# A change to a kernel

A Trainium2 kernel in raw Bass. Each change is traced through the code before it is run; then its result is given, and at the end why.

## The inputs

From the reference program:

~~~python
D_MODEL = 1024
BATCH = 1
SEQ = 256
DEPTH = 2
GRID_W = 64
RMS_EPS = 1e-6
LB_FLOOR = 1e-12
MASK_VALUE = -1e30
A_DK = 128
A_DV = A_DK
A_WIDTH = D_MODEL // 2
A_HEADS = A_WIDTH // A_DK
HGRN_CHUNK = 32
B_DH = 64
B_WIDTH = D_MODEL - A_WIDTH
B_HEADS = B_WIDTH // B_DH
NA_KR = 8
NA_KC = 16
C_CONFIGS = ((128, 1), (512, 4), (2048, 16))
C_GROUPS = len(C_CONFIGS)
C_DH = 64
C_WIDTH = D_MODEL // 2
C_HPG = C_WIDTH // C_DH
ATTN_BLOCK = 128
POOL_WINDOWS = (2, 4, 8, 16)
POOL_CH = D_MODEL - C_WIDTH
POOL_GC = POOL_CH // len(POOL_WINDOWS)
D_FF = ((8 * D_MODEL // 3 + 255) // 256) * 256
FFN_CONV = 3
EVEN_IN = 5 * A_WIDTH + 3 * B_WIDTH
ODD_IN = 3 * C_GROUPS * C_WIDTH + POOL_CH
MIX_W = D_MODEL
N_EVEN = (DEPTH + 1) // 2
N_ODD = DEPTH // 2
kernel_name = 'hybrid_hgrn2_natten_dilated_pool_encoder'
F32 = jnp.float32
_drawn_inputs = setup_inputs
def setup_inputs(seed: int = 0) -> dict:
    key = jax.random.key(seed)
    ks = jax.random.split(key, 20)
    nrm = lambda k, shape, s=1.0: s * jax.random.normal(k, shape, F32)
    return {
        'x': nrm(ks[0], (BATCH, SEQ, D_MODEL)),
        'c': nrm(ks[1], (BATCH, D_MODEL)),
        'ada_w': nrm(ks[2], (DEPTH, D_MODEL, 6 * D_MODEL), 0.5 * D_MODEL ** -0.5),
        'ada_b': nrm(ks[3], (DEPTH, 6 * D_MODEL), 0.02),
        'norm_mix_g': 1.0 + nrm(ks[4], (DEPTH, D_MODEL), 0.1),
        'norm_ffn_g': 1.0 + nrm(ks[5], (DEPTH, D_MODEL), 0.1),
        'even_w_in': nrm(ks[6], (N_EVEN, D_MODEL, EVEN_IN), D_MODEL ** -0.5),
        'even_w_out': nrm(ks[7], (N_EVEN, MIX_W, D_MODEL), MIX_W ** -0.5),
        'hgrn_lb_logits': nrm(ks[8], (N_EVEN, A_WIDTH)),
        'hgrn_norm_g': 1.0 + nrm(ks[9], (N_EVEN, A_DV), 0.1),
        'na_rpb': nrm(ks[10], (N_EVEN, B_HEADS, 2 * NA_KR - 1, 2 * NA_KC - 1), 0.1),
        'odd_w_in': nrm(ks[11], (N_ODD, D_MODEL, ODD_IN), D_MODEL ** -0.5),
        'odd_w_out': nrm(ks[12], (N_ODD, MIX_W, D_MODEL), MIX_W ** -0.5),
        'pool_w': nrm(ks[13], (N_ODD, len(POOL_WINDOWS), POOL_GC, POOL_GC), POOL_GC ** -0.5),
        'pool_scale': 1.0 + nrm(ks[14], (N_ODD, POOL_CH), 0.1),
        'ffn_w_up': nrm(ks[15], (DEPTH, D_MODEL, 2 * D_FF), D_MODEL ** -0.5),
        'ffn_conv_w': nrm(ks[16], (DEPTH, FFN_CONV, D_FF), FFN_CONV ** -0.5),
        'ffn_conv_b': nrm(ks[17], (DEPTH, D_FF), 0.02),
        'ffn_w_down': nrm(ks[18], (DEPTH, D_FF, D_MODEL), D_FF ** -0.5),
        'final_norm_g': 1.0 + nrm(ks[19], (D_MODEL,), 0.1),
    }
def setup_inputs(seed=0):
    import zlib
    import numpy as np
    out = dict(_drawn_inputs(seed))
    spreads = {}
    factors = {'hgrn_norm_g': 3.635, 'na_rpb': 8.0, 'pool_scale': 3.041, 'ffn_conv_b': 8.0}
    for name, (base, spread) in spreads.items():
        noise = np.random.default_rng([zlib.crc32(name.encode()), seed]).standard_normal(out[name].shape)
        drawn = base * np.exp(spread * noise) if base else spread * noise
        out[name] = __import__('jax').numpy.asarray(drawn.astype(out[name].dtype))
    for name, factor in factors.items():
        out[name] = (out[name] * factor).astype(out[name].dtype)
    return out
~~~

## The kernel

This version passes the check below. Parts that the changes do not touch are left out, as marked.

~~~python
from contextlib import ExitStack
from functools import partial
import numpy as np
import concourse.bass as bass
from concourse import mybir
ALU = mybir.AluOpType
ACT = mybir.ActivationFunctionType
AX_X = mybir.AxisListType.X
F32 = mybir.dt.float32
F32R = mybir.dt.float32r
I32 = mybir.dt.int32
P = 128
D = 1024
T = 256
KT = D // P
TT = T // P
# ... lines 17 to 21 left out
GRID_W, NA_KR, NA_KC = 64, 8, 16
NA_HEADS, DH = 8, 64
A_HEADS = 4
# ... lines 25 to 28 left out
UNIT = 2048
RAW = 4
# ... lines 31 to 37 stand in the diff
BESIDE_ENDS = 11
LATE_TILES = (1, 2, 1, 2, 1, 2, 1, 2, 1, 1, 1, 1, 1, 1, 1, 1, 1, 1, 1, 1)
LAST_TILES = tuple(range(4, 20, 2))
LEVELS = (1, 2, 4, 8, 16, 32, 64, 128)
GLA_STEPS = 1 + len(LEVELS)
GLA_DONE = 2 * GLA_STEPS - 1
SB = 64
SMALL = 1 + LEVELS.index(SB)
STEPS = 16
RES = 4
ROW = T + 2 * T // RES
C_ID, C_MEAN, C_EPS = 0, 128, 256
C_PICK = C_EPS + 1
C_HMEAN = C_PICK + 63
C_NAT = C_HMEAN + P
C_LVL = C_NAT + GRID_W
C_FLIP = C_LVL + (SMALL - 1) * SB
C_DIST = C_FLIP + P
C_INV = C_DIST + TT * ROW
C_ALL = C_INV + 4 * T
V_C, V_ADAB = 0, 8
# ... lines 59 to 67 stand in the diff
    a = np.zeros((P, C_ALL), np.float32)
    p = np.arange(P)
# ... lines 70 to 86 left out
    first = np.clip(c - NA_KC // 2, 0, GRID_W - NA_KC)
# ... lines 88 to 99 left out
def encoder(nc, x, c, ada_w, ada_b, norm_mix_g, norm_ffn_g, even_w_in, even_w_out, hgrn_lb_logits, hgrn_norm_g,
            na_rpb, odd_w_in, odd_w_out, pool_w, pool_scale, ffn_w_up, ffn_conv_w, ffn_conv_b, ffn_w_down,
            final_norm_g, consts_in, out):
    with ExitStack() as ctx:
# ... lines 104 to 113 left out
        def sem(name):
            return ctx.enter_context(nc.semaphore(name))
        w_raw = sb("w_raw", [P, RAW, UNIT])
        at_w = place[0]
        w_hi = sb("w_hi", [P, SPLIT, UNIT], F32R)
        w_lo = sb("w_lo", [P, SPLIT, UNIT], F32R)
        ada_raw = sb("ada_raw", [P, 2, 1024])
        mod_acc = sb("mod_acc", [P, 4096])
        xT = sb("xT", [P, KT, T])
        work = sb("work", [P, KT, T])
        consts = sb("consts", [P, C_ALL])
        vecs = sb("vecs", [P, V_ALL])
        cact = sb("cact", [P, KT])
        mods = sb("mods", [P, 2, 48])
# ... lines 128 to 136 left out
        h_hi = sb("h_hi", [P, KT, T], F32R)
        h_lo = sb("h_lo", [P, KT, T], F32R)
        arena = place[0]
        assert arena + 69 * 1024 <= nc.sbuf_usable_end, (arena, nc.sbuf_usable_end)
        K = 1024
# ... lines 142 to 153 left out
        ns = at("ns", [P, 4, T], F32, arena + 44 * K)
        npt = at("npt", [P, 2, TT * P], F32, arena + 48 * K)
        ntok = at("ntok", [P, 2, P], F32, arena + 50 * K)
        diag = at("diag", [P, A_HEADS * TT, SB], F32, arena + 20 * K)
        att = at("att", [P, A_HEADS, TT, T], F32, arena + 32 * K)
        qk = at("qk", [P, 4, A_HEADS * T], F32, arena + 52 * K)
        own_k = at("own_k", [P, A_HEADS * T], F32, h_at + 4 * K)[:]
        o_sq = at("o_sq", [P, A_HEADS * T], F32, arena + 44 * K)[:]
# ... lines 162 to 185 left out
        acc = ctx.enter_context(nc.psum_tensor("acc", [P, 2, 512], F32))
        big = ctx.enter_context(nc.psum_tensor("big", [P, 4, 512], F32))
        aux = ctx.enter_context(nc.psum_tensor("aux", [P, 2, 512], F32))
        diag_banks = [aux[:, 0], aux[:, 1], acc[:, 0], acc[:, 1]]
# ... lines 190 to 203 left out
        s_hi, s_lo, w_used = sem("s_hi"), sem("s_lo"), sem("w_used")
        ada_landed = [sem(f"ada_landed{i}") for i in range(2)]
        rest_landed = [sem(f"rest_landed{i}") for i in range(2)]
        late_landed = [sem(f"late_landed{i}") for i in range(4)]
        last_landed = [sem(f"last_landed{i}") for i in range(2)]
        ada_used, acc_zeroed, mod_summed, mod_ready = sem("ada_used"), sem("acc_zeroed"), sem("mod_summed"), sem("mod_ready")
        rows_turned, vecs_ready, x_turned, x_ready, cact_ready = (
            sem("rows_turned"), sem("vecs_ready"), sem("x_turned"), sem("x_ready"), sem("cact_ready"))
        gain_ready, norm_sq, norm_sum, rstd_ready, norm_mul, h_hi_ready, h_lo_ready = (
            sem("gain_ready"), sem("norm_sq"), sem("norm_sum"), sem("rstd_ready"), sem("norm_mul"), sem("h_hi_ready"),
            sem("h_lo_ready"))
        rms_ready, gla_rms = sem("rms_ready"), sem("gla_rms")
        sq_added, half_used, sq_summed, fin_ready = sem("sq_added"), sem("half_used"), sem("sq_summed"), sem("fin_ready")
        z_evicted, x_updated, dve_chain = sem("z_evicted"), sem("x_updated"), sem("dve_chain")
# ... lines 218 to 224 left out
        lb_diff, lb_exp, lb_ready, gate_act, gates_ready, gla_done, diag_taken, att_copied, att_ready = (
            sem("lb_diff"), sem("lb_exp"), sem("lb_ready"), sem("gate_act"), sem("gates_ready"),
            sem("gla_done"), sem("diag_taken"),
            sem("att_copied"), sem("att_ready"))
        gla_out, gla_sq, gla_mean, gla_normed = sem("gla_out"), sem("gla_sq"), sem("gla_mean"), sem("gla_normed")
        own_ready, gla_grown = sem("own_ready"), sem("gla_grown")
        down_summed, mod_gathered, mod_kept = sem("down_summed"), sem("mod_gathered"), sem("mod_kept")
        pool_step, pool_mixed, pool_taken = sem("pool_step"), sem("pool_mixed"), sem("pool_taken")
        y_turned, y_copied = sem("y_turned"), [[sem(f"y_copied{t}{half}") for half in (0, 1)] for t in range(TT)]
        def stream(eng, first, count, unroll, step):
            trips = count // unroll
            if trips > 1:
                with eng.Fori(0, trips) as i:
                    for j in range(unroll):
                        step(i, first + j)
            elif trips == 1:
                for j in range(unroll):
                    step(0, first + j)
            for j in range(trips * unroll, count):
                step(0, first + j)
# ... lines 245 to 255 left out
        def _(sp):
# ... lines 257 to 300 left out
            sp.dma_start(consts[:, C_HMEAN:C_DIST], consts_in[:, C_HMEAN:C_DIST]).then_inc(s_const, 16)
            rpb_rows = 2 * NA_KC - 1
            for rr in (0, 1):
                first = (NA_KR - 1 - 2 - rr) * rpb_rows + NA_KC - 1 - (GRID_W - 1)
                src = bass.AP(na_rpb.tensor, na_rpb.offset + first,
                              [[1, GRID_W], [(2 * NA_KR - 1) * rpb_rows, NA_HEADS], [1, RPB_RUN]])
                sp.dma_start(nflip[rr * GRID_W:(rr + 1) * GRID_W, :, 0:RPB_RUN], src).then_inc(s_bias, 16)
# ... lines 308 to 316 stand in the diff
            sp.dma_start(poolw[:], pool_w[0].rearrange("g c d -> c g d")).then_inc(s_odd, 16)
            up(0, UP0)
            down(0, DN0)
            def late_tile(j):
                k, q, slot = j // 3, j % 3, late_slot[j]
                sp.wait_ge(ada_used, ADA3 + max([0] + [i + 1 for i in range(j) if late_slot[i] == slot]))
                sp.dma_start(late_home[slot], ada_w[1, k * P:(k + 1) * P, 2048 + q * 1024:3072 + q * 1024]).then_inc(
# ... lines 324 to 343 left out
            sp.wait_ge(s_out, 16 * 2 * TT)
        @block.gpsimd
        def _(pool):
            def tile_in(l, k, q, slot, i2, t2):
                pool.wait_ge(ada_used, i2 * 2 + 2 * t2 + slot - 1)
                src = ada_w[l].rearrange("(k p) n -> k p n", p=P)[bass.ds(k, 1), :, q:q + 1024]
                pool.dma_start(ada_raw[:, slot, :], src.rearrange("k p n -> p (k n)")).then_inc(ada_landed[slot], 16)
            def head(l, base):
                tile_in(l, 0, 0, 0, 0, base // 2)
                tile_in(l, 0, 1024, 1, 0, base // 2)
# ... lines 354 to 363 stand in the diff
                ins.then_inc(pool_step, 1)
# ... lines 365 to 371 stand in the diff
                f = tot[0].rearrange("p (d n) -> p d n", d=2)[:, :, h * T:(h + 1) * T]
                ins = pool.tensor_scalar(f, f, lbt[:, 5, h:h + 1], lbt[:, 4, h:h + 1], ALU.mult, ALU.add)
            link(ins)
            pool.wait_ge(gate_act, 5)
            for h in range(A_HEADS):
                cols = slice(h * T, (h + 1) * T)
# ... lines 378 to 382 left out
            pool.tensor_tensor(own_k, qk[:, 0, :], qk[:, 3, :], ALU.add).then_inc(own_ready, 1)
# ... lines 384 to 389 stand in the diff
                    if k > 1:
                        pool.wait_ge(sq_summed, base + k - 1)
                    pool.tensor_tensor(squared[idx][:, 0, :], squared[idx][:, 0, :], squared[idx][:, k, :],
                                       ALU.add).then_inc(sq_summed, 1)
# ... lines 394 to 396 left out
            pool.wait_ge(ada_used, ADA3 + 12)
# ... lines 398 to 419 left out
        def _(act):
            def split_hi(i, n, parts=(0, 1)):
                if isinstance(i, int) and n >= UNITS:
                    return
                if not isinstance(i, int) or n >= SPLIT:
                    act.wait_ge(w_used, i * 4 + n - SPLIT + 1)
                act.wait_ge(w_landed[n % RAW], (i + n // RAW + 1) * 32)
                for half in parts:
                    part = slice(half * UNIT // 2, (half + 1) * UNIT // 2)
                    nc.scalar.activation(w_hi[:, n % SPLIT, part], w_raw[:, n % RAW, part], ACT.Copy).then_inc(s_hi, 1)
# ... lines 430 to 461 left out
            def in_step(first, zbuf, scale):
                def step(i, n):
                    act.wait_ge(w_used, i * 4 + n + 1)
                    to = zbuf[:, bass.ds(i * 4 + (n - first), 1), :].rearrange("p u n -> p (u n)")
                    nc.scalar.activation(to, acc[:, (n - first) % 2, :], ACT.Copy, scale=scale).then_inc(z_evicted, 1)
                    if isinstance(i, int) and n + SPLIT in (EO, EO + 1):
                        return
                    split_hi(i, n + SPLIT)
                return step
# ... lines 471 to 485 left out
            def attend(base, scores, kept, tokens, placed, beside=lambda s: None):
                width = scores.shape[2]
                for s in range(STEPS + 7):
                    if s < STEPS:
                        act.wait_ge(shifted, base + s + 1)
                        nc.scalar.activation(scores[:, s % 4, :], scores[:, s % 4, :], ACT.Exp,
                                             bias=stat[:, s % 4, 1:2], accum_out=stat[:, s % 4, 2:3]).then_inc(exp_done, 1)
                    if 0 <= s - 2 < STEPS:
                        r = s - 2
                        act.wait_ge(turned, base + r + 1)
                        if r >= 2:
                            act.wait_ge(attended, base + r - 1)
                        nc.scalar.activation(kept[:, r % 2, :], aux[:, r % 2, 0:width], ACT.Copy).then_inc(probs_kept, 1)
                    if s >= 7 and (s - 6) % 2:
                        j = (s - 6) // 2
# ... lines 501 to 528 stand in the diff
                        split_hi(0, n + SPLIT)
                    if n < first + N_EO - 1:
                        k = 2 * (n - first)
                        act.wait_ge(x_updated, KT * (idx - 1) + k + 2)
                        nc.scalar.activation(squared[idx][:, k:k + 2, :], xT[:, k:k + 2, :], ACT.Square).then_inc(norm_sq, 2)
# ... lines 534 to 640 left out
        def _(dve):
# ... lines 642 to 646 left out
            def split_lo(i, n, parts=(0, 1)):
                if isinstance(i, int) and n >= UNITS:
                    return
                for half in parts:
                    part = slice(half * UNIT // 2, (half + 1) * UNIT // 2)
# ... lines 652 to 661 stand in the diff
                                         op0=ALU.mult, op1=ALU.add).then_inc(ada_used, 1)
            def keep_mods(e, count, bank):
                dve.wait_ge(mod_gathered, e + 1)
# ... lines 665 to 673 stand in the diff
                                         in1=vecs[:, v:v + KT], op0=ALU.add, op1=ALU.mult).then_inc(gain_ready, 1)
            def reciprocal_rms(idx):
# ... lines 676 to 695 left out
            def mixed_lo(value, part):
                dve.wait_ge(h_hi_ready, value)
                dve.tensor_tensor(h_lo[:, part, :], work[:, part, :], h_hi[:, part, :].bitcast(F32),
                                  ALU.subtract).then_inc(h_lo_ready, 1)
            dve.wait_ge(cact_ready, 1)
            sums = mod_acc[:, 0:2048]
            for k in range(KT):
# ... lines 703 to 705 left out
                else:
                    dve.wait_ge(ada_used, k)
                    dve.scalar_tensor_tensor(out=sums, in0=ada_first[k], scalar=cact[:, k:k + 1], in1=sums,
                                             op0=ALU.mult, op1=ALU.add).then_inc(ada_used, 1)
# ... lines 710 to 712 left out
            take_mods(0, 0, 0, 16, aux[:, 1])
            make_gain(0, 0, 8, V_NMIX)
            norm(0, mods[:, 0, 0:8])
            split_lo(0, 1)
# ... lines 717 to 743 stand in the diff
            link(dve.tensor_tensor(lbt[:, 0, :], lbt[:, 3, :], lbt[:, 3, :], ALU.subtract))
            dve.tensor_scalar(lbt[:, 4, :], lbt[:, 0, :], LB_FLOOR, None, ALU.max)
            dve.tensor_scalar(lbt[:, 5, :], lbt[:, 0, :], -1.0, 1.0, ALU.mult, ALU.add).then_inc(lb_ready, 1)
            def attend(base, scores, tok, shift, beside=lambda s: None):
# ... lines 748 to 767 left out
            def nat_shift(s, h, t):
                e = 2 - 2 * t
                return dve.scalar_tensor_tensor(out=ns[:, s % 4, :], in0=big[:, s % 3, 0:T], scalar=SCALE,
                                                op0=ALU.mult, op1=ALU.add,
                                                in1=nbias[:, h, e:e + 4, :].rearrange("p e c -> p (e c)"))
            def dil_shift(s):
                h, t = 2 * (s // 4) + s % 2, s // 2 % 2
# ... lines 775 to 796 stand in the diff
                    pairs = tot[n].rearrange("p (b two) -> p b two", two=2)
                    link(dve.tensor_tensor(tot[n + 1], pairs[:, :, 0], pairs[:, :, 1], ALU.mult))
                for c in (0, 1):
# ... lines 800 to 836 stand in the diff
                    last = n == first + N_EO - 1
                    if n >= first + 2:
# ... lines 839 to 842 left out
                        dve.tensor_tensor(sq[:, 0:2, :], sq[:, 0:2, :], sq[:, k:k + 2, :], ALU.add).then_inc(sq_added, 1)
                    for g in (0, 1):
                        k, bank = 2 * (n - first) + g, (n - first + (g if last else 0)) % 2
# ... lines 846 to 869 left out
            def ffn(l, first_up, first_down, idx):
# ... lines 871 to 874 left out
                def up_step(adding):
                    def step(i, n):
                        u = n - first_up
                        a = u % 2
                        nu = i * 4 + (l * FT + u)
                        tap = lambda j: vecs[:, bass.ds(i * 4 + (V_CW + l * 3 * FT + j * FT + u), 1)]
                        dve.wait_ge(conv_mid, nu + 1)
                        dve.scalar_tensor_tensor(out=conv[:, a, 1:T], in0=acc[:, a, 0:T - 1], scalar=tap(0),
                                                 in1=conv[:, a, 1:T], op0=ALU.mult, op1=ALU.add).then_inc(conv_taps, 1)
                        dve.wait_ge(conv_taps, nu * 2 + 1)
                        dve.scalar_tensor_tensor(out=conv[:, a, 0:T - 1], in0=acc[:, a, 1:T], scalar=tap(2),
                                                 in1=conv[:, a, 0:T - 1], op0=ALU.mult, op1=ALU.add).then_inc(conv_taps, 1)
                        split_lo(i, n + SPLIT, (0,))
                        dve.wait_ge(silu_ready, nu + 1)
# ... lines 889 to 895 stand in the diff
                                          hid_hi[:, bass.ds(i * 4 + u, 1), :].rearrange("p u n -> p (u n)").bitcast(F32),
                                          ALU.subtract).then_inc(hid_lo_ready, 1)
                    return step
# ... lines 899 to 902 left out
                else:
                    for u in range(N_UP):
# ... lines 905 to 915 stand in the diff
                    take_mods(4, 1, 40, 8, aux[:, 1])
                for k in range(KT):
                    if k < KT - 1:
                        dve.wait_ge(down_summed, 4 * l + k // 2 + 1)
                    else:
                        dve.wait_ge(w_used, first_down + N_DN)
                    summed = acc[:, 0, 0:T] if k == KT - 1 else big[:, k // 2, (k % 2) * T:(k % 2 + 1) * T]
                    dve.scalar_tensor_tensor(out=xT[:, k, :], in0=summed,
                                             scalar=mods[:, l, 40 + k:41 + k], in1=xT[:, k, :], op0=ALU.mult,
                                             op1=ALU.add).then_inc(x_updated, 1)
# ... lines 926 to 979 left out
        def _(pe):
            def three(dst, w, h, start, stop, swap=False):
                for n, (a, b) in enumerate(((w[0], h[0]), (w[0], h[1]), (w[1], h[0]))):
                    lhsT, rhs = (b, a) if swap else (a, b)
                    ins = pe.matmul(dst, lhsT, rhs, start=start and n == 0, stop=stop and n == 2, skip_group_check=True)
                return ins
            BREAKS = ((), (8,), (5, 10))
            def split_ready(i, per, n):
                pe.wait_ge(s_lo, i * (2 * per) + 2 * n + 2)
            def feature_major(n, a, h_from=None, order=range(KT), per=1, beside=()):
                steps = [(k, g) for k in order for g in (0, 1)] if h_from is not None else \
                    [(k, g) for g in (0, 1) for k in range(KT)]
                for count, (k, g) in enumerate(steps):
                    if h_from is not None and count % (2 * per) == 0:
                        pe.wait_ge(h_lo_ready, h_from + count // (2 * per) + 1)
                    cols = slice(k * 256 + g * P, k * 256 + (g + 1) * P)
                    ins = three(acc[:, a, g * T:(g + 1) * T], (w_hi[:, n % SPLIT, cols], w_lo[:, n % SPLIT, cols]),
                                (h_hi[:, k, :], h_lo[:, k, :]), count == 0 if h_from is not None else k == 0,
                                count >= len(steps) - 2 if h_from is not None else k == KT - 1)
                    if count + 1 in BREAKS[len(beside)]:
                        beside[BREAKS[len(beside)].index(count + 1)]()
                ins.then_inc(w_used, 1)
# ... lines 1002 to 1014 left out
            def units(first, start, count, form, freed, freed_base, fresh=2, h_from=None):
                def step(i, n):
                    split_ready(i, 2, n)
                    if not isinstance(i, int) or n - first >= fresh:
                        pe.wait_ge(freed, i * (2 * freed_per) + (freed_base + (n - first) * freed_per - freed_per))
                    form(n, (n - first) % 2, **({"h_from": h_from} if h_from is not None and n == start else {}))
                freed_per = 2 if freed is x_updated else 1
                head = min(count, max(0, first + fresh - start))
                for n in range(start, start + head):
                    step(0, n)
                stream(pe, start + head, count - head, 2, step)
# ... lines 1026 to 1042 left out
            def norm_sum_of_sums(idx, l):
                pe.wait_ge(sq_added, 2 * l + 2)
                for n, k in enumerate((0, 1, KT - 2, KT - 1)):
                    pe.wait_ge(norm_sq, KT * idx + k + 1)
                    ins = pe.matmul(aux[:, 0, 0:T], mean_w, squared[idx][:, k, :], start=(n == 0), stop=(n == 3),
                                    skip_group_check=True)
                ins.then_inc(norm_sum, 1)
            def last_of(n, a):
                for g in (0, 1):
                    if g:
                        pe.wait_ge(x_updated, (KT if n < OO else 3 * KT) - 2)
                    for k in range(KT):
                        cols = slice(k * 256 + g * P, k * 256 + (g + 1) * P)
                        ins = three(acc[:, (a + g) % 2, g * T:(g + 1) * T], (w_hi[:, n % SPLIT, cols], w_lo[:, n % SPLIT, cols]),
                                    (h_hi[:, k, :], h_lo[:, k, :]), k == 0, k == KT - 1)
# ... lines 1058 to 1070 stand in the diff
            pe.wait_ge(s_ident, 16)
            pe.wait_ge(s_rows, 16 * 11)
            pe.transpose(aux[:, 0, 0:104], rows_a[:], ident[0:104, 0:104])
            pe.transpose(aux[:, 0, 104:197], rows_b[:], ident[0:93, 0:93])
# ... lines 1075 to 1150 left out
            flat = qk[:].rearrange("p a n -> p (a n)")
            pe.wait_ge(own_ready, 1)
            pe.wait_ge(gates_ready, 1)
            for s in range(GLA_STEPS):
                h = LEVELS[s - 1]
                for c in (0, 1):
                    if s >= 2:
                        pe.wait_ge(gla_grown, 2 * (s - 2) + c + 1)
                    if s >= 4 and s < SMALL and c == 0:
                        pe.wait_ge(diag_taken, s - 3)
                    if s == SMALL and c == 0:
                        pe.wait_ge(out_placed, STEPS // 2)
                    for hd in (2 * c, 2 * c + 1):
                        if s < SMALL:
                            for b in range(T // SB):
                                tok = hd * T + b * SB
                                row, col = (b % 2) * SB, (hd * TT + b // 2) * SB
                                to = diag_banks[s % 4][row:row + SB, col:col + SB]
                                if s == 0:
                                    ins = pe.matmul(to, own_k[:, tok:tok + SB], qT[:, tok:tok + SB], start=True, stop=True,
                                                    skip_group_check=True)
                                    continue
                                for side, k, q in ((1, 0, 2), (0, 3, 1)):
                                    ins = pe.matmul(side_of(to, h, side), qk[:, k, tok:tok + SB],
                                                    side_of(qk[:, q, tok:tok + SB], h, side), start=True, stop=True,
                                                    skip_group_check=True)
                            continue
                        for b in range(T // (2 * h)):
                            for d in (0, 1):
                                left, right = 2 * h * b, 2 * h * b + h
                                ktok, qtok = (left, right) if d == 0 else (right, left)
                                row, t = ktok % P, ktok // P
                                k0, q0 = (0 if d == 0 else 3) * S + hd * T + ktok, (2 if d == 0 else 1) * S + hd * T + qtok
                                ins = pe.matmul(big[row:row + h, hd, t * T + qtok:t * T + qtok + h], flat[:, k0:k0 + h],
# ... lines 1185 to 1205 stand in the diff
                def down_unit(i, n):
                    split_ready(i, 2, n)
                    u = n - first_down
                    pe.wait_ge(hid_lo_ready, i * 4 + (l * FT + 2 * u + 2))
                    last = isinstance(i, int) and u == N_DN - 1
                    order = [(kk, g) for g in range(KT) for kk in (0, 1)] if last else \
                        [(kk, g) for kk in (0, 1) for g in range(KT)]
                    for kk, g in order:
                        hk = bass.ds(i * 4 + (2 * u + kk), 1)
                        hh = [a[:, hk, :].rearrange("p u n -> p (u n)") for a in (hid_hi, hid_lo)]
                        cols = slice(kk * D + g * P, kk * D + (g + 1) * P)
                        ins = three(acc[:, 0, 0:T] if g == KT - 1 else big[:, g // 2, (g % 2) * T:(g % 2 + 1) * T],
                                    (w_hi[:, n % SPLIT, cols], w_lo[:, n % SPLIT, cols]), hh,
                                    isinstance(i, int) and u == 0 and kk == 0 and (g % 2 == 0 or g == KT - 1),
                                    last and kk == 1)
                        if last and kk and g in (1, 3, 5, 6):
                            ins.then_inc(down_summed, 1)
                    ins.then_inc(w_used, 1)
# ... lines 1224 to 1242 stand in the diff
                lanes = (slice(0, DH), slice(DH, 2 * DH))
                def rows(lane, first, g, tok0, tokens):
# ... lines 1245 to 1395 left out
~~~

## The check

Each version is built for the chip and then run in the instruction-level simulator with its race detector on. The run must end, and the outputs must be finite and agree with the reference within bounds. A version can fail by a data race, a semaphore race, a deadlock, NaN or inf, wrong values, a read of memory that it has not written, or a refusal by the build. The simulator fills memory that was never written with NaN and refuses most reads of bytes that still belong to an earlier tile.

## Change 1, to the kernel above

~~~diff
--- before.py
+++ after.py
@@ -31,7 +31,8 @@
 SPLIT = 2
 EI, EO, UP0, DN0, OI, OO, UP1, DN1, UNITS = (0, 16, 20, 42, 53, 73, 77, 99, 110)
 N_EI, N_EO, N_UP, N_DN, N_OI, N_OO = 16, 4, FT, FT // 2, 20, 4
-ADA1, ADA2, ADA3, ADA4, ADAS = 8, 40, 56, 80, 88
+ADA1, ADA2, ADA3, ADA4, ADAS = 8, 32, 56, 80, 88
+ADA1_POOL = 20
 ODD = (0, 2, 4, 6, 8, 10, 12, 14, 16, 18, 19, 1, 3, 5, 7, 9, 11, 13, 15, 17)
 FIRST_HEADS, POOL_UNITS, LAST_SCORES = 9, 11, 17
 BESIDE = {9: (0,), 10: (1,), 11: (2,), 12: (3,), 13: (4,), 14: (5,), 15: (6,), 16: (7,), 18: (8,), 19: (9, 10)}
@@ -59,9 +60,9 @@
 V_NMIX, V_NFFN, V_FIN, V_PSC, V_LB, V_HG, V_CB = 104, 120, 136, 144, 148, 152, 153
 V_CW = 197
 V_ALL = V_CW + 2 * 3 * FT
-NORM_AT = (0, 10, 18, 29)
+NORM_AT = (0, 11, 19, 30)
 ADDED = 5
-MIX_AT = (8, 26)
+MIX_AT = (8, 27)
 def slope(g, h):
     return 2.0 ** (-8.0 * (g * C_HEADS + h + 1) / (C_GROUPS * C_HEADS))
 def shape_constants():
@@ -308,9 +309,9 @@
                 project(even_w_in[0], EI, 7 + rr, skip=6 + rr)
             project(even_w_in[0], EI, N_EI, skip=8)
             project(even_w_out[0], EO, N_EO)
-            for tile in range(20, 32):
+            for tile in range(ADA1_POOL, ADA2 - ADA1):
                 sp.wait_ge(ada_used, ADA1 + tile - 1)
-                k, q, slot = tile // 4, tile % 4, tile % 2
+                k, q, slot = tile % KT, tile // KT, tile % 2
                 sp.dma_start(ada_raw[:, slot, :], ada_w[0, k * P:(k + 1) * P, 2048 + q * 1024:3072 + q * 1024]).then_inc(
                     rest_landed[slot], 16)
             sp.dma_start(consts[:, C_DIST:], consts_in[:, C_DIST:]).then_inc(s_odd, 16)
@@ -354,10 +355,10 @@
                 with pool.Fori(1, KT) as k:
                     for q in (0, 1):
                         tile_in(l, k, q * 1024, q, k, base // 2)
-            def rest(l, base, first=0, last=KT):
-                with pool.Fori(first, last) as k:
-                    for q in range(4):
-                        tile_in(l, k, 2048 + q * 1024, q % 2, k * 2, base // 2 + q // 2)
+            def block_of(l, col, base, pairs=KT // 2):
+                with pool.Fori(0, pairs) as kk:
+                    for slot in (0, 1):
+                        tile_in(l, kk * 2 + slot, col, slot, kk, base // 2)
             done = [0]
             def link(ins):
                 done[0] += 1
@@ -365,7 +366,9 @@
                 pool.wait_ge(pool_step, done[0])
             pool.wait_ge(mod_gathered, 1)
             pool.memset(mod_acc[:], 0.0).then_inc(acc_zeroed, 1)
-            rest(0, ADA1, 0, 5)
+            block_of(0, 2048, ADA1)
+            block_of(0, 3072, ADA1 + KT)
+            block_of(0, 4096, ADA1 + 2 * KT, (ADA1_POOL - 2 * KT) // 2)
             pool.wait_ge(lb_ready, 1)
             pool.wait_ge(gate_act, 4)
             for h in range(A_HEADS):
@@ -384,6 +387,7 @@
             pool.wait_ge(mod_gathered, 2)
             pool.memset(mod_acc[:], 0.0).then_inc(acc_zeroed, 1)
             head(1, ADA2)
+            block_of(0, 5120, ADA2 + 2 * KT)
             def add_squares(idx, base):
                 for k in range(1, ADDED):
                     pool.wait_ge(norm_sq, KT * idx + k + 1)
@@ -501,28 +505,36 @@
                         act.wait_ge(out_turned, base // 2 + j + 1)
                         nc.scalar.activation(placed(j), tokens(big[:, 3, 0:P]), ACT.Copy).then_inc(out_placed, 1)
                     beside(s)
-            attend(0, ns, npt, lambda a: a, lambda j: work[:, 4 + j // 2, (j % 2) * P:(j % 2 + 1) * P])
+            def beside_heads(s):
+                if s in (8, 10):
+                    split_hi(0, EO, ((s - 8) // 2,))
+                if s in (12, 14):
+                    split_hi(0, EO + 1, ((s - 12) // 2,))
+            attend(0, ns, npt, lambda a: a, lambda j: work[:, 4 + j // 2, (j % 2) * P:(j % 2 + 1) * P], beside_heads)
             nc.scalar.activation(gT, gT, ACT.Silu).then_inc(gate_act, 1)
             preload(ACT.Sqrt)
-            act.wait_ge(gla_done, GLA_DONE)
-            flat = att[0:SB].rearrange("p h t n -> p h (t n)")
-            for cols in (slice(SB, 6 * SB), slice(7 * SB, 8 * SB)):
-                nc.scalar.activation(flat[:, :, cols], big[0:SB, :, cols], ACT.Copy).then_inc(att_copied, 1)
+            act.wait_ge(gla_done, 1)
+            nc.scalar.activation(diag[:], diag_banks[0].rearrange("p (b q) -> p b q", q=SB), ACT.Copy).then_inc(diag_taken, 1)
             act.wait_ge(out_placed, STEPS // 2)
             nc.scalar.activation(h_hi[:, 4:8, :], work[:, 4:8, :], ACT.Copy).then_inc(h_hi_ready, 1)
-            split_hi(0, EO)
+            act.wait_ge(gla_done, GLA_DONE - 2)
+            flat = att[:].rearrange("p h t n -> p h (t n)")
+            for row, col in ((0, SB), (0, 7 * SB), (SB, 0), (SB, 6 * SB)):
+                nc.scalar.activation(flat[row:row + SB, :, col:col + SB], big[row:row + SB, :, col:col + SB], ACT.Copy)
+            act.wait_ge(gla_done, GLA_DONE)
+            nc.scalar.activation(flat[:, 0:2, P:T + P], big[:, 0:2, P:T + P], ACT.Copy).then_inc(att_copied, 1)
             for b in (0, 1):
                 act.wait_ge(gla_out, b + 1)
-                nc.scalar.activation(work[:, 2 * b:2 * b + 2, :].rearrange("p k t -> p (k t)"), acc[:, b, :],
+                nc.scalar.activation(work[:, 2 * b:2 * b + 2, :].rearrange("p k t -> p (k t)"), big[:, b, :],
                                      ACT.Copy).then_inc(gla_sq, 1)
-                nc.scalar.activation(o_sq[:, b * 512:(b + 1) * 512], acc[:, b, :], ACT.Square).then_inc(gla_sq, 1)
+                nc.scalar.activation(o_sq[:, b * 512:(b + 1) * 512], big[:, b, :], ACT.Square).then_inc(gla_sq, 1)
             for b in (0, 1):
                 act.wait_ge(gla_mean, b + 1)
                 nc.scalar.activation(o_rms[:, b * 512:(b + 1) * 512], aux[:, b, :], ACT.Sqrt,
                                      bias=consts[:, C_EPS:C_EPS + 1]).then_inc(gla_rms, 1)
-            split_hi(0, EO + 1)
-            act.wait_ge(gla_normed, 2)
-            nc.scalar.activation(h_hi[:, 0:4, :], work[:, 0:4, :], ACT.Copy).then_inc(h_hi_ready, 1)
+            for b in (0, 1):
+                act.wait_ge(gla_normed, b + 1)
+                nc.scalar.activation(h_hi[:, 2 * b:2 * b + 2, :], work[:, 2 * b:2 * b + 2, :], ACT.Copy).then_inc(h_hi_ready, 1)
             def out_projection(first, idx):
                 for n in range(first, first + N_EO):
                     if n < first + N_EO - 1:
@@ -652,10 +664,10 @@
                     dve.wait_ge(s_hi, i * 8 + 2 * n + half + 1)
                     dve.tensor_tensor(w_lo[:, n % SPLIT, part], w_raw[:, n % RAW, part],
                                       w_hi[:, n % SPLIT, part].bitcast(F32), ALU.subtract).then_inc(s_lo, 1)
-            def add_tile(k, q, slot, i2, t2, landed=ada_landed, before=ADA1):
-                dve.wait_ge(ada_used, i2 * 2 + 2 * t2 + slot - 1)
+            def add_tile(k, q, slot, i2, t2, landed=ada_landed, before=ADA1, apart=0):
+                dve.wait_ge(ada_used, i2 * 2 + 2 * t2 + slot - apart)
                 if before == ADA1 and t2 >= ADA2 // 2:
-                    before += 12
+                    before += ADA2 - ADA1 - ADA1_POOL
                 dve.wait_ge(landed[slot], (i2 + t2 + 1 - before // 2) * 16)
                 sums = mod_acc[:, q * 1024:(q + 1) * 1024]
                 dve.scalar_tensor_tensor(out=sums, in0=ada_raw[:, slot, :], scalar=cact[:, bass.ds(k, 1)], in1=sums,
@@ -665,9 +677,10 @@
                 dve.tensor_copy(mod_rows[0:count, :], bank[0:count, 0:P]).then_inc(mod_kept, 1)
             def take_mods(e, l, first, count, bank):
                 dve.wait_ge(mod_summed, e + 1)
-                cols = slice(V_ADAB + 48 * l + first, V_ADAB + 48 * l + first + count)
-                dve.tensor_tensor(mods[:, l, first:first + count], bank[:, P:P + count], vecs[:, cols],
-                                  ALU.add).then_inc(mod_ready, 1)
+                at = 48 * l + first
+                cols = slice(V_ADAB + at, V_ADAB + at + count)
+                dve.tensor_tensor(mods[:].rearrange("p l n -> p (l n)")[:, at:at + count], bank[:, P:P + count],
+                                  vecs[:, cols], ALU.add).then_inc(mod_ready, 1)
                 dve.wait_ge(mod_ready, e + 1)
             def make_gain(idx, l, first, v):
                 dve.scalar_tensor_tensor(out=gain[:, idx, :], in0=mods[:, l, first:first + KT], scalar=1.0,
@@ -717,27 +730,34 @@
             logits = vecs[:, V_LB:V_LB + A_HEADS]
             dve.tensor_tensor(lbt[:, 0, :], logits, logits, ALU.subtract).then_inc(lb_diff, 1)
             dve.wait_ge(acc_zeroed, 1)
-            def in_step(first, base, tile0, per):
-                def step(i, n):
-                    if not (isinstance(i, int) and n + SPLIT in (EO, EO + 1, OO, OO + 1)):
-                        split_lo(i, n + SPLIT)
-                    for tile in range(tile0 + per * (n - first), tile0 + per * (n - first + 1)):
-                        add_tile(i * per + tile // 4, tile % 4, tile % 2, i * 2 * per, base // 2 + tile // 2)
-                return step
+            def add_first(tile):
+                pooled = tile < ADA1_POOL
+                add_tile(tile % KT, tile // KT, tile % 2, 0, (ADA1 + tile) // 2, ada_landed if pooled else rest_landed,
+                         ADA1 if pooled else ADA1 + ADA1_POOL)
+            def in_loop(i, n):
+                split_lo(i, n + SPLIT)
+                add_tile(i * 4 + (n - EI), 0, n % 2, i * 2, (ADA1 + n - EI) // 2)
+            def in_step(n, tiles):
+                if n + SPLIT < EO:
+                    split_lo(0, n + SPLIT)
+                for tile in tiles:
+                    add_first(tile)
             def keep_bias(first, last):
                 for b in range(first, last):
                     dve.wait_ge(bias_turned, b + 1)
                     mask = consts[:, C_NAT:C_NAT + GRID_W].unsqueeze(1).to_broadcast([P, 6, GRID_W])
                     dve.tensor_tensor(nbias[:, b], big[:, b % 4, 0:6 * GRID_W].rearrange("p (e c) -> p e c", c=GRID_W), mask,
                                       ALU.add).then_inc(bias_kept, 1)
-            stream(dve, EI, 8, 4, in_step(EI, ADA1, 0, 1))
-            stream(dve, EI + 8, 2, 4, in_step(EI + 8, ADA1, 8, 2))
+            stream(dve, EI, 8, 4, in_loop)
+            in_step(EI + 8, (8, 9))
+            in_step(EI + 9, (10, 11))
             dve.wait_ge(s_const, 16)
             keep_bias(0, 4)
-            stream(dve, EI + 10, 2, 4, in_step(EI + 8, ADA1, 8, 2))
+            in_step(EI + 10, (12, 13))
+            in_step(EI + 11, (14, 15))
             keep_bias(4, NA_HEADS)
-            for n, tile, count in ((12, 16, 2), (13, 18, 1), (14, 19, 1), (15, 20, 0)):
-                in_step(EI + n, ADA1, tile, count)(0, EI + n)
+            for n, tiles in ((12, (16, 17)), (13, (18,)), (14, (19,)), (15, ())):
+                in_step(EI + n, tiles)
             dve.wait_ge(lb_exp, 1)
             link(dve.reciprocal(lbt[:, 2, :], lbt[:, 1, :]))
             link(dve.tensor_tensor(lbt[:, 3, :], lbt[:, 1, :], lbt[:, 2, :], ALU.mult))
@@ -775,22 +795,21 @@
                 col = C_DIST + t * ROW
                 return dve.scalar_tensor_tensor(out=cs[s % 4], in0=consts[:, col:col + ROW], scalar=-slope(0, h),
                                                 in1=big[:, s % 2, 0:ROW], op0=ALU.mult, op1=ALU.add)
-            def add_rest(tile):
-                add_tile(tile // 4, tile % 4, tile % 2, 0, (ADA1 + tile) // 2, rest_landed, ADA1 + 20)
-            def later_tiles(s):
-                if s < STEPS + 2 and s % 2:
-                    add_rest(20 + s // 2)
-            attend(0, ns, ntok, nat_shift, later_tiles)
+            def beside_heads(s):
+                if s in (1, 3, 5, 7):
+                    add_first(ADA1_POOL + s // 2)
+                if s in (10, 12):
+                    split_lo(0, EO, ((s - 10) // 2,))
+                if s in (14, 16):
+                    split_lo(0, EO + 1, ((s - 14) // 2,))
+            attend(0, ns, ntok, nat_shift, beside_heads)
             def take_diag(s):
                 dve.wait_ge(gla_done, 2 * s + 1)
                 src = diag_banks[s % 4].rearrange("p (b q) -> p b q", q=SB)
-                if s == 0:
-                    dve.tensor_copy(diag[:], src).then_inc(diag_taken, 1)
-                else:
-                    dve.wait_ge(diag_taken, s)
-                    col = C_LVL + (s - 1) * SB
-                    mask = consts[:, col:col + SB].bitcast(I32).unsqueeze(1).to_broadcast([P, A_HEADS * TT, SB])
-                    dve.copy_predicated(diag[:], mask, src).then_inc(diag_taken, 1)
+                dve.wait_ge(diag_taken, s)
+                col = C_LVL + (s - 1) * SB
+                mask = consts[:, col:col + SB].bitcast(I32).unsqueeze(1).to_broadcast([P, A_HEADS * TT, SB])
+                dve.copy_predicated(diag[:], mask, src).then_inc(diag_taken, 1)
             dve.wait_ge(own_ready, 1)
             for n in range(len(LEVELS) - 1):
                 if n < len(LEVELS) - 2:
@@ -800,37 +819,35 @@
                     dve.wait_ge(gla_done, 2 * (n + 1) + c)
                     grow(dve, 2, 1, n, c)
                     grow(dve, 0, 0, n, c).then_inc(gla_grown, 1)
-                take_diag(n)
-            add_rest(29)
-            dve.wait_ge(gla_done, GLA_DONE)
-            flat = att[SB:P].rearrange("p h t n -> p h (t n)")
-            for cols in (slice(0, SB), slice(2 * SB, 7 * SB)):
-                dve.tensor_copy(flat[:, :, cols], big[SB:P, :, cols])
+                if n:
+                    take_diag(n)
             dve.wait_ge(diag_taken, SMALL)
             for q in range(P // SB):
                 rows = slice(SB * q, SB * (q + 1))
                 for t in range(TT):
-                    ins = dve.tensor_copy(att[rows, :, t, t * P + SB * q:t * P + SB * (q + 1)],
-                                          diag[rows].rearrange("p (h t) q -> p h t q", t=TT)[:, :, t, :])
-            ins.then_inc(att_ready, 1)
+                    dve.tensor_copy(att[rows, :, t, t * P + SB * q:t * P + SB * (q + 1)],
+                                    diag[rows].rearrange("p (h t) q -> p h t q", t=TT)[:, :, t, :])
+            dve.wait_ge(gla_done, GLA_DONE)
+            dve.tensor_copy(att[:, 2:4].rearrange("p h t n -> p h (t n)")[:, :, P:T + P], big[:, 2:4, P:T + P]).then_inc(
+                att_ready, 1)
             mixed_lo(MIX_AT[0] + 1, slice(4, 8))
-            add_rest(30)
-            add_rest(31)
-            split_lo(0, EO)
-            for b in (0, 1):
+            keep_mods(1, 24, acc[:, 1])
+            take_mods(1, 0, 16, 24, acc[:, 1])
+            make_gain(1, 0, 32, V_NFFN)
+            def head_pair(b):
                 part = slice(b * 512, (b + 1) * 512)
                 o = work[:, 2 * b:2 * b + 2, :].rearrange("p k t -> p (k t)")
                 dve.wait_ge(gla_rms, b + 1)
                 link(dve.reciprocal(o_rms[:, part], o_rms[:, part]))
+                if b:
+                    mixed_lo(MIX_AT[0] + 2, slice(0, 2))
                 link(dve.scalar_tensor_tensor(out=o, in0=o, scalar=vecs[:, V_HG:V_HG + 1], in1=o_rms[:, part],
                                               op0=ALU.mult, op1=ALU.mult))
                 dve.wait_ge(gate_act, 6)
                 dve.tensor_tensor(o, o, gT[:, part], ALU.mult).then_inc(gla_normed, 1)
-            keep_mods(1, 32, big[:, 0])
-            mixed_lo(MIX_AT[0] + 2, slice(0, 4))
-            split_lo(0, EO + 1)
-            take_mods(1, 0, 16, 32, big[:, 0])
-            make_gain(1, 0, 32, V_NFFN)
+            head_pair(0)
+            head_pair(1)
+            mixed_lo(MIX_AT[0] + 3, slice(2, 4))
             def out_projection(l, first):
                 sq = squared[1 + 2 * l]
                 for n in range(first, first + N_EO):
@@ -889,7 +906,7 @@
                         dve.tensor_tensor(hid[:, a, :], gated[:, a, :], acc[:, a, T:2 * T], ALU.mult).then_inc(hid_ready, 1)
                         split_lo(i, n + SPLIT, (1,))
                         if adding:
-                            add_tile(i * 2 + u // 2, u % 2, u % 2, i * 2, ADA2 // 2 + u // 2)
+                            add_tile(i * 2 + u // 2, u % 2, u % 2, i * 2, ADA2 // 2 + u // 2, apart=1)
                         dve.wait_ge(hid_hi_ready, nu + 1)
                         dve.tensor_tensor(hid_lo[:, bass.ds(i * 4 + u, 1), :].rearrange("p u n -> p (u n)"),
                                           hid[:, a, :],
@@ -905,11 +922,16 @@
                         up_step(False)(0, first_up + u)
                         if u in LAST_TILES:
                             late_tile(24 + LAST_TILES.index(u))
-                stream(dve, first_down, N_DN - SPLIT, 4, lambda i, n: split_lo(i, n + SPLIT))
+                def down_step(i, n):
+                    split_lo(i, n + SPLIT)
+                    u = n - first_down
+                    if l == 0 and u < KT:
+                        add_tile(i * 4 + u, 2, u % 2, i * 2, (ADA2 + 2 * KT) // 2 + u // 2)
+                stream(dve, first_down, N_DN - SPLIT, 4, down_step)
                 if l == 0:
-                    keep_mods(2, 16, aux[:, 1])
+                    keep_mods(2, 24, aux[:, 1])
                     split_lo(0, OI)
-                    take_mods(2, 1, 0, 16, aux[:, 1])
+                    take_mods(2, 0, 40, 24, aux[:, 1])
                     make_gain(2, 1, 8, V_NMIX + KT)
                 else:
                     keep_mods(4, 8, aux[:, 1])
@@ -1058,13 +1080,16 @@
                     if g == 0:
                         ins.then_inc(half_used, 1)
                 ins.then_inc(w_used, 1)
-            def mod_sum(e, tiles, count, bank, at=0):
+            def mod_part(count, bank, blocks, first, last):
+                for g in range(first, last):
+                    pick = consts[:, C_PICK + 31 - g:C_PICK + 31 - g + count]
+                    ins = pe.matmul(bank[0:count, 0:P], pick, mod_acc[:, blocks[g] * P:(blocks[g] + 1) * P], start=g == 0,
+                                    stop=g == count - 1, skip_group_check=True)
+                if last == count:
+                    ins.then_inc(mod_gathered, 1)
+            def mod_sum(e, tiles, count, bank, blocks=range(32)):
                 pe.wait_ge(ada_used, tiles)
-                for g in range(count):
-                    pick = consts[:, C_PICK + 31 - g:C_PICK + 31 - g + count]
-                    ins = pe.matmul(bank[0:count, 0:P], pick, mod_acc[:, (at + g) * P:(at + g + 1) * P], start=g == 0,
-                                    stop=g == count - 1)
-                ins.then_inc(mod_gathered, 1)
+                mod_part(count, bank, blocks, 0, count)
             def mod_turn(e, count, bank):
                 pe.wait_ge(mod_kept, e + 1)
                 pe.transpose(bank[:, P:P + count], mod_rows[0:count, :], ident[0:count, 0:count]).then_inc(mod_summed, 1)
@@ -1185,21 +1210,49 @@
                                                 flat[:, q0:q0 + h], start=True, stop=True, skip_group_check=True)
                     if s or c:
                         ins.then_inc(gla_done, 1)
-            pe.wait_ge(att_copied, 2)
+                if s == SMALL - 1:
+                    pe.wait_ge(ada_used, ADA2)
+                    pe.wait_ge(diag_taken, 4)
+                    mod_part(24, acc[:, 1], range(24), 0, 6)
+                elif s == SMALL:
+                    mod_part(24, acc[:, 1], range(24), 6, 18)
+                elif s == GLA_STEPS - 1:
+                    mod_part(24, acc[:, 1], range(24), 18, 24)
+            pe.wait_ge(att_copied, 1)
             pe.wait_ge(att_ready, 1)
             for b in (0, 1):
                 for hd in (2 * b, 2 * b + 1):
                     for t in range(TT):
                         v = ze[:, 6 + hd // 2, t * T + (hd % 2) * P:t * T + (hd % 2 + 1) * P]
-                        ins = pe.matmul(acc[:, b, (hd % 2) * T:(hd % 2 + 1) * T], v, att[:, hd, t, :], start=(t == 0),
+                        ins = pe.matmul(big[:, b, (hd % 2) * T:(hd % 2 + 1) * T], v, att[:, hd, t, :], start=(t == 0),
                                         stop=(t == TT - 1))
                 ins.then_inc(gla_out, 1)
-            for b in (0, 1):
+            def head_mean(b):
                 pe.wait_ge(gla_sq, 2 * b + 2)
                 pe.matmul(aux[:, b, :], hmean_w, o_sq[:, b * 512:(b + 1) * 512], start=True, stop=True).then_inc(
                     gla_mean, 1)
-            mod_sum(1, ADA2, 32, big[:, 0])
-            mod_turn(1, 32, big[:, 0])
+            def part_of(n, u, ks, ready, first=False, last=False):
+                split_ready(0, 2, n)
+                pe.wait_ge(h_lo_ready, ready)
+                for count, k in enumerate(ks):
+                    for g in (0, 1):
+                        cols = slice(k * 256 + g * P, k * 256 + (g + 1) * P)
+                        ins = three(acc[:, u, g * T:(g + 1) * T], (w_hi[:, n % SPLIT, cols], w_lo[:, n % SPLIT, cols]),
+                                    (h_hi[:, k, :], h_lo[:, k, :]), first and count == 0 and g == 0,
+                                    last and count == len(ks) - 1)
+                if last:
+                    ins.then_inc(w_used, 1)
+            mod_turn(1, 24, acc[:, 1])
+            head_mean(0)
+            part_of(EO, 0, (4, 5), MIX_AT[0] + 1, first=True)
+            head_mean(1)
+            part_of(EO, 0, (6, 7), MIX_AT[0] + 1)
+            pe.wait_ge(mod_ready, 2)
+            part_of(EO + 1, 1, (4, 5, 6, 7), MIX_AT[0] + 1, first=True)
+            for u in (0, 1):
+                part_of(EO + u, u, (0, 1), MIX_AT[0] + 2)
+            for u in (0, 1):
+                part_of(EO + u, u, (2, 3), MIX_AT[0] + 3, last=True)
             def ffn(l, first_up, first_down, idx):
                 norm_sum_of_sums(idx, l)
                 units(first_up, first_up, N_UP, feature_major, hid_ready, l * FT, h_from=NORM_AT[idx])
@@ -1224,19 +1277,17 @@
                 down_unit(0, first_down)
                 stream(pe, first_down + 1, N_DN - 3, 2, down_unit)
                 if l == 0:
-                    mod_sum(2, ADA3, 16, aux[:, 1])
+                    mod_sum(2, ADA3, 24, aux[:, 1], (*range(16, 24), *range(16)))
                 else:
-                    mod_sum(4, ADAS, 8, aux[:, 1], 24)
+                    mod_sum(4, ADAS, 8, aux[:, 1], range(24, 32))
                 down_unit(0, first_down + N_DN - 2)
                 if l == 0:
-                    mod_turn(2, 16, aux[:, 1])
+                    mod_turn(2, 24, aux[:, 1])
                 else:
                     mod_turn(4, 8, aux[:, 1])
                 down_unit(0, first_down + N_DN - 1)
-            halves_at = lambda value, order: lambda n, a: feature_major(n, a, value, order, KT // 2)
-            for u in range(N_EO):
-                form = halves_at(MIX_AT[0], (4, 5, 6, 7, 0, 1, 2, 3)) if u == 0 else last_of if u == 3 else feature_major
-                units(EO, EO + u, 1, form, x_updated, 0)
+            for u in (2, 3):
+                units(EO, EO + u, 1, feature_major if u == 2 else last_of, x_updated, 0)
             ffn(0, UP0, DN0, 1)
             norm_sum_down(2, 0)
             def dil_scores(h, t):
~~~

### Trace

1. The diff, in order.
 - Constants: `ADA2` 40→32, `ADA1_POOL` = 20, `NORM_AT` and `MIX_AT` shifted by one.
 - SP: tiles 20..23 instead of 20..31, with new k and q.
 - Pool: `block_of` replaces `rest`, plus a block of layer 0 at column 5120.
 - ACT: `EO`/`EO+1` splits move beside attention. ACT takes diagonal 0 from aux[:,0]. It copies `big` to `att` in five pieces. The head output is read from `big`, and `h_hi[0:4]` comes in two halves.
 - DVE: `add_tile` gains `apart`, and `take_mods` uses a flat index. Tile helpers, the `att` copies, the head pairs and tiles in `down_step` are new.
 - PE: `mod_part` goes into acc[:,1] between levels. Head output goes to big[:,0:2], `part_of` handles the first two output units, and sum 2 has 24 blocks.

2. Tile counters. For tile j, `add_tile` waits for `ada_used` >= 8+j, because `2*t2+slot` = 8+j. Consecutive tiles now share `sums`, so this read after write is ordered. Pool's `slot-1` gives 8+j-1, which means tile j-2 has left its slot. j=0 needs landed[0]>=16, j=7 needs landed[1]>=64 and j=19 needs landed[1]>=160. Pool sends 8+8+4 = 20 tiles, ten per slot. The counts agree.

3. SP tiles. j=20: k=4, q=2, t2=14, and with `before`=28 the wait is 16. j=23: k=7, landed[1]>=32. Their issue waits are 27..30, so each slot is free. Pool's head tile 32 waits for 31, after tile 22 of that numbering (index 30). This closes.

4. Second block. At `t2>=16`, `before` = 8+(32-8-20) = 12. Index 32 waits for (16+1-6)*16 = 176, the eleventh landing of slot 0. Index 48 waits for 19*16, after 10+8. In `down_step` nine steps run: a two-trip loop over u=0..3, then u=8, which adds nothing. That is eight tiles, ending at 56 = `ADA3`. With `apart=1`, `up_step` waits for index-1, enough for two alternating q columns.

5. Modulation columns. Sum 1 covers 24 blocks: layer 0, chunks 16..39. Sum 2 uses blocks 16..23, then 0..15. They land at flat 40..63, that is layer 0 chunks 40..47 and layer 1 chunks 0..15. `vecs` is contiguous in the same order. The residual reads `mods[:, l, 40+k]` after `take_mods(2, ...)`. The pick columns stay inside 63. This closes.

6. Splits beside attention. ACT splits at s=8, 10, 12, 14 and DVE at s=10, 12, 14, 16, so `s_hi` 33..36 are met in order. `w_used` 15 and 16 come from in-projection units, before attention as far as printed. No cycle appears. DVE's inner attention stages are left out.

7. Does ACT overwrite `own_k` too early? `own_k` sits at `h_at + 4 * K`, which would be `h_hi[:, 4:8]` if `h_at` is the start of `h_hi` (its definition is left out). The copy now precedes the end of the levels. Only the s=0 matmuls read `own_k`, and ACT has passed `act.wait_ge(gla_done, 1)`, raised by the last of them. The Trainium skill's TensorE page says matmuls complete in program order. This closes.

8. Diagonals. s=0..6 use aux0, aux1, acc0, acc1, aux0, aux1, acc0. PE waits for `diag_taken` 1, 2, 3 at s=4, 5, 6. ACT supplies count 1 and DVE counts 2..7. `take_diag(1)` waits for ACT's write. Before `mod_part` writes acc[:,1], PE waits for `diag_taken` 4, so s=3 is read. The bank is not used by s=6 (acc0). The partial sum stays open there undisturbed through s=7 and s=8, which write `big`. This closes.

9. Coverage of `att`. s=7, h=64 gives rows 0 at columns 64 and 448, and rows 64 at columns 0 and 384. These are exactly the four (row, col) pairs. s=8 gives all rows at columns 128..383, which is `P:T+P`. The diagonals fill 0 and 384 for the low rows, 64 and 448 for the high rows. All 512 columns are written, so the values are complete.

10. Are those four copies ordered against s=8? ACT starts at `act.wait_ge(gla_done, GLA_DONE - 2)`, value 15, the last matmul of s=7. It then reads `big[row:row + SB, :, col:col + SB]`, all four banks on partitions 0..63 or 64..127. PE at s=8 waits only for `gla_grown` 13 and 14. DVE raises those after `gla_done` 14 and 15 and never waits for ACT's copies. PE then writes big[0:128, hd, 128:384], the same banks and quadrants. No `att_copied` or other ACT semaphore stands before it. The twelve `mod_part` matmuls after s=7 only spend time. The bytes are disjoint, but the Trainium skill's PSUM page says a disjoint address in the same bank and quadrant still collides between TensorE writing and ScalarE reading. The old code waited for `GLA_DONE` first.

11. Timing of that pair. Four copies of 256 elements from PSUM cost roughly 0.4 us each, about 1.6 us. Twelve fp32 matmuls plus the growth wait may last longer. So a timed overlap may not occur, while the ordering is absent on every schedule.

12. A second pair: after `GLA_DONE` DVE reads big[:,2:4] on all partitions. ACT's four earlier copies also read banks 2 and 3, and DVE does not wait for `att_copied`. `diag_taken` says nothing of them. The old pair split by rows 0:64 and 64:128, which are separate quadrants. This is again unordered, though ACT probably finishes first.

13. Head output. PE waits for `att_copied` 1 and `att_ready` 1 before writing big[:,0:2]. The last ACT copy and the last DVE copy carry these increments. Head means go to aux0 and aux1, drained by `diag_taken` 7, which DVE met before `att_ready`.

14. acc[:,1]: DVE keeps rows after `mod_gathered` 2, PE turns after `mod_kept` 2, and PE waits for `mod_ready` 2 before `part_of(EO + 1, 1, ...)`. acc0 was drained at s=6. In `part_of`, one `first_mm` clears the bank and the other half finds clear bits. Bits then persist over the interleaving with the other bank. This closes.

15. `h_lo_ready`: 8, then 9 (4:8), 10 (0:2), 11 (2:4), matching waits 9, 10, 11 and `NORM_AT[1]` = 11. The odd layer runs 27 to 30. DVE's wait for `h_hi_ready` 10 needs `gla_normed` 1, already raised, so no deadlock. Units 2 and 3 wait for `x_updated` 2 and 4, correct for two banks.

16. The homes of `poolw`, `tot` and `o_rms` are left out, so the earlier `poolw` load and the earlier `att` writes cannot be tested against overlays.

17. Counts, columns and accumulation hold. The printed weakness is step 10, then step 12: accesses to one bank and quadrant by two engines with no semaphore between. If the checker tests by actual overlap, the filler matmuls may hide it and the version passes. If it tests by order, a PSUM bank conflict is reported. The forecast leans narrowly to the race.

Verdict before the run: it fails with a data race (chance of passing: 46 in 100).

### Result

The version failed with a data race.

~~~text
PsumBankConflict: PSUM bank conflict (core 0): PE WRITE(big) and the earlier Activation READ(big) both use PSUM bank 2, partitions 0-31, and nothing orders them: the earlier instruction is Activation instruction #127 and engine PE is only synchronized with Activation instructions through #124.
Prior Instruction I-1198 : ACT Activation out=[dt.float32@att_90_set+448:[[2048, 64], [512, 4], [1, 64]]] in=[dt.float32@big_set+448:[[2048, 64], [512, 4], [1, 64]], 0, 1, 0] func=ActivationFunctionType.Copy 
Current Instruction I-5183 :  PE Matmult wait:S[gla_grown]>=13 out=[dt.float32@big_set+128:[[2048, 128], [1, 128]]] in=[dt.float32@qk_91_set+2176:[[4096, 128], [1, 128]], dt.float32@qk_91_set:[[4096, 128], [1, 128]]] start_tensor_calc=True stop_tensor_calc=True tile_size=(128, 128) tile_position=(0, 0) 
~~~

## Trying a fix

Step 10 found it: the PE WRITE(big) waiting for `gla_grown` 13 is the first matmul at s=8, and Activation #127, reading `big` at +448 on 64 partitions, is ACT's second corner copy. PE must wait for all four; `gla_done` 17 then orders step 12's DVE read too.

~~~diff
--- before.py
+++ after.py
@@ -521,5 +521,6 @@
             flat = att[:].rearrange("p h t n -> p h (t n)")
             for row, col in ((0, SB), (0, 7 * SB), (SB, 0), (SB, 6 * SB)):
-                nc.scalar.activation(flat[row:row + SB, :, col:col + SB], big[row:row + SB, :, col:col + SB], ACT.Copy)
+                ins = nc.scalar.activation(flat[row:row + SB, :, col:col + SB], big[row:row + SB, :, col:col + SB], ACT.Copy)
+            ins.then_inc(att_copied, 1)
             act.wait_ge(gla_done, GLA_DONE)
             nc.scalar.activation(flat[:, 0:2, P:T + P], big[:, 0:2, P:T + P], ACT.Copy).then_inc(att_copied, 1)
@@ -1186,4 +1187,6 @@
                     if s == SMALL and c == 0:
                         pe.wait_ge(out_placed, STEPS // 2)
+                    if s == GLA_STEPS - 1 and c == 0:
+                        pe.wait_ge(att_copied, 1)
                     for hd in (2 * c, 2 * c + 1):
                         if s < SMALL:
@@ -1219,5 +1222,5 @@
                 elif s == GLA_STEPS - 1:
                     mod_part(24, acc[:, 1], range(24), 18, 24)
-            pe.wait_ge(att_copied, 1)
+            pe.wait_ge(att_copied, 2)
             pe.wait_ge(att_ready, 1)
             for b in (0, 1):
~~~

The four copies need only `gla_done` 15, raised before the new wait, so no cycle forms. The fifth copy waits for `gla_done` 17, so its increment is ordered after PE's wait for 1, and the head output waits for 2. DVE's read of banks 2 and 3 follows through `gla_done`. The remaining risk is a second fault in the overlays or loads whose lines are left out, such as the early writes of `att` and `diag`. Chance of passing: 77 in 100.

The patched version passed the check.

The run confirms that ordering s=8 behind the four copies clears the report; on a chip it was not run. The patch cures the fault. It gives up the overlap of those copies with s=8 and keeps their early start. Holding all four back to `GLA_DONE` would also order them, but step 12's pair would then need its own wait. The forecast's "need only `gla_done` 15" leaves out `act.wait_ge(out_placed, STEPS // 2)`, already met there.

## Why change 1 failed

The deciding rule is in the message and in the Trainium skill's PSUM page: order is needed per bank and quadrant. The first kernel held ACT's reads until `GLA_DONE`, and PE next waited for `att_copied`. On a chip an overlap raises PSUM_COLLISION and can corrupt the read; whether these instructions would overlap in time was not run.

The trace in hindsight. Step 10 decided it and holds. The result settles the doubt in steps 11 and 17: the checker objected because "nothing orders them", so the twelve filler matmuls hid nothing. The durations in step 11 are estimates, not run. Step 12's second pair, DVE reading big[:,2:4] beside ACT's copies, is unordered in the failing version but not shown by the message. The patched version orders it through PE: `gla_done` 17 now comes after the wait for `att_copied`. Step 7 rested on the left-out `h_at`, step 6 partly on left-out attention lines, and step 16 left overlays open.

To carry over. When a PSUM read is moved ahead of the producer's last level, check that the producer's next write to the same bank and quadrant is ordered after that read, directly or through another engine, even when the columns are disjoint. Check also that a read of that bank and quadrant by a third engine is ordered against it, since two reads collide as well.
